# A change to a kernel

A Trainium2 kernel in raw Bass. Each change is traced through the code before it is run; then its result is given, and at the end why.

## The inputs

From the reference program:

~~~python
D_MODEL = 1024
BATCH = 1
SEQ = 512
DEPTH = 1
D_MIX = D_MODEL
D_LRU = D_MIX // 2
D_CONV = D_MIX - D_LRU
LRU_HEADS = 8
LRU_HEAD_DIM = D_LRU // LRU_HEADS
LRU_CONV_WIDTH = 4
LRU_C = 8.0
LRU_A_MIN = 0.9
LRU_A_MAX = 0.999
CONV_GROUPS = 8
CONV_GROUP_DIM = D_CONV // CONV_GROUPS
CONF_KERNEL = 31
PEER_HEADS = 8
PEER_N_KEYS = 128
PEER_N_EXPERTS = PEER_N_KEYS ** 2
PEER_D_QUERY = 256
PEER_HALF = PEER_D_QUERY // 2
PEER_TOPK = 16
PEER_BLOCK = 128
EPS = 1e-6
DEPTH_2 = 2
N_A_LAYERS = (DEPTH_2 + 1) // 2
N_B_LAYERS = DEPTH_2 - N_A_LAYERS
HEAD_DIM = 64
N_HEADS = D_MODEL // HEAD_DIM
N_KV = 4
GQA_R = N_HEADS // N_KV
KV_DIM = N_KV * HEAD_DIM
NUM_BUCKETS = 32
MAX_DISTANCE = 2048
CMP_BLOCK = 32
CMP_STRIDE = 16
CMP_HIDDEN = 256
SEL_BLOCK = 64
SEL_TOPN = 8
SEL_Q_CHUNK = 16
FORCE_BONUS = 100.0
WIN = 256
BAND_BLOCK = 128
DILATIONS = ((128, 1), (512, 4), (2048, 16))
N_DIL = len(DILATIONS)
FFN_HIDDEN = -(-8 * D_MODEL // (3 * 256)) * 256
RMS_EPS = 1e-6
def setup_inputs(seed=0):
    out = dict(first_inputs(seed))
    for name, value in second_inputs(seed + 1).items():
        if name != "x":
            out[name + "_2"] = value
    return out
def setup_inputs(seed=0):
    import zlib
    import numpy as np
    out = dict(_drawn_inputs(seed))
    spreads = {}
    factors = {'lru_b_rg': 6.112,
     'lru_b_ig': 5.395,
     'beta_lru': 2.999,
     'beta_conv': 2.772,
     'a_b_gate_2': 3.275,
     'a_pe_k_2': 8.0,
     'kv_norm_2': 4.103}
    for name, (base, spread) in spreads.items():
        noise = np.random.default_rng([zlib.crc32(name.encode()), seed]).standard_normal(out[name].shape)
        drawn = base * np.exp(spread * noise) if base else spread * noise
        out[name] = __import__('jax').numpy.asarray(drawn.astype(out[name].dtype))
    for name, factor in factors.items():
        out[name] = (out[name] * factor).astype(out[name].dtype)
    return out
~~~

## The kernel

This version passes the check below. Parts that the changes do not touch are left out, as marked.

~~~python
from contextlib import ExitStack
import numpy as np
import concourse.bass as bass
from concourse import mybir
P = 128
ALU = mybir.AluOpType
ACT = mybir.ActivationFunctionType
F32 = mybir.dt.float32
F32R = mybir.dt.float32r
I32 = mybir.dt.int32
U32 = mybir.dt.uint32
AX_X = mybir.AxisListType.X
T = 512
TT = T // P
D = 1024
DK = D // P
# ... lines 17 to 20 left out
PH, NKEY, TOPK = 8, 128, 16
SLOTS = PH * TOPK
HP = 2 * PH
NH, DH, NKV = 16, 64, 4
GR = NH // NKV
FK = 2816 // P
NBUCKET = 32
NCMP = (T - 32) // 16 + 1
CMP_POS = 32
# ... lines 30 to 46 left out
VEC = {}
_at = 0
for _name, _n in (("mix_g", DK), ("lru_w", LRU_TAPS * LK), ("lru_b", LK), ("b_rg", 2 * LK), ("b_ig", 2 * LK),
                  ("lam", 2 * LK), ("conf_w", CONF_TAPS * LK), ("conf_b", LK), ("conf_g", LK), ("conf_nb", LK),
                  ("beta_lru", LK), ("beta_conv", LK), ("ffn_g", DK), ("fin1_g", DK), ("a_mix_g", DK),
                  ("b_mix_g", DK), ("a_ffn_g", DK), ("b_ffn_g", DK), ("kv_g", DK), ("fin2_g", DK)):
    VEC[_name] = _at
# ... lines 54 to 60 stand in the diff
_u = _o = 0
for _name, _n, _k in STREAM:
    FIRST_UNIT[_name], FIRST_TILE[_name] = _u, _o
    _u += _n
    _o += _n // 2 if _k == 11 else _n
ARENA = 32000
# ... lines 67 to 80 stand in the diff
class Steps:
    def __init__(self, eng, sem):
        self.eng, self.sem, self.base, self.k = eng, sem, 0, 0
    def do(self, ins):
        ins.then_inc(self.sem, 1)
# ... lines 86 to 94 left out
        self.s, self.start, self.end, self.per = steps, start, end, per
    def __enter__(self):
        self.before = self.s.base, self.s.k
# ... lines 98 to 105 left out
def program(nc, t):
    with ExitStack() as ctx:
        def sb(name, shape, dtype=F32):
            return ctx.enter_context(nc.sbuf_tensor(name, shape, dtype))
        def sem(name):
            return ctx.enter_context(nc.semaphore(name))
        ps = ctx.enter_context(nc.psum_tensor("ps", [P, 8, 512], F32))
# ... lines 113 to 116 left out
        sq = sb("sq", [P, DK, T])
        rstd = sb("rstd", [P, T])
        std = sb("std", [P, T])
        ring = sb("ring", [P, RING, 11 * P])
        vec = sb("vec", [P, NVEC])
        consts = sb("consts", [P, NCONST])
        held = sb("held", [P, 7])
        in_gain, first_gain2 = sb("in_gain", [P, DK]), sb("first_gain2", [P, DK])
# ... lines 125 to 129 left out
        arena = sb("arena", [P, ARENA])
        rows_dram = nc.dram_tensor("bias_rows", (NH, ROWLEN), F32).ap()
        ident = consts[:, 0:P]
# ... lines 133 to 136 left out
        eps = consts[:, 4 * P + TOPK:4 * P + TOPK + 1]
        flip = consts[:, 4 * P + TOPK + 1:5 * P + TOPK + 1]
        center = consts[:, 5 * P + TOPK + 1:]
        class Region:
            def __init__(self, at=0):
                self.at = at
            def take(self, *shape):
                size = int(np.prod(shape))
                ap = arena[:, self.at:self.at + size]
                self.at += size
                assert self.at <= ARENA, self.at
                names = "abcd"[:len(shape)]
                if len(shape) > 1:
                    ap = ap.rearrange(f"p ({' '.join(names)}) -> p {' '.join(names)}",
                                      **dict(zip(names[:-1], shape[:-1])))
                return ap
# ... lines 153 to 160 left out
        def bank(b):
            return ps[:, b, :]
# ... lines 163 to 179 left out
        low = e.take(4, 2 * D)
        qT = low[:, 3, :].rearrange("p (a b) -> p a b", b=T)
        q_first = low[:, 3, :].rearrange("p (a b) -> p a b", b=P)
        skT = e.take(HP, NKEY)
# ... lines 184 to 204 left out
        proj = a.take(20, T)
        vtok = a.take(2, TT, 256)
        hg = a.take(2, 2, 2, 2 * NCMP)
# ... lines 208 to 233 stand in the diff
        n_hi, n_lo = rounded("n_hi", n_at, DK, T), rounded("n_lo", sq_at, DK, T)
        at = [arena_at + 4 * f.at + 4 * x for x in (0, FK * T)] + [arena_at + 4 * (ARENA - 11 * P * x) for x in (4, 2)]
# ... lines 236 to 255 left out
        w_landed = [sem(f"w_landed{j}") for j in range(RING)]
        unit_done = sem("unit_done")
        tile_drained = sem("tile_drained")
        split_hi, split_lo = sem("split_hi"), sem("split_lo")
        n_split_hi, n_split_lo = sem("n_split_hi"), sem("n_split_lo")
        square_ready, square_added, mean_done, root_done = (sem(x) for x in (
            "square_ready", "square_added", "mean_done", "root_done"))
# ... lines 263 to 269 stand in the diff
        sigb_ready, glu_ready, xc_ready = sem("sigb_ready"), sem("glu_ready"), sem("xc_ready")
        gates_ready, gates_read, a_ready, w_ready, root_ready = (sem(x) for x in (
# ... lines 272 to 284 left out
        def stream(pe, name, rhs):
            _, units, kt = next(s for s in STREAM if s[0] == name)
# ... lines 287 to 304 left out
        def split_rests(pool, name):
            _, units, kt = next(s for s in STREAM if s[0] == name)
            with pool.Fori(0, units // RING) as i:
                for j in range(RING):
                    pool.wait_ge(split_hi, split_units[name] + RING * i + j + 1)
                    pool.tensor_tensor(w_lo[:, j % 2, 0:kt * P], ring[:, j, 0:kt * P], w_hi[:, j % 2, 0:kt * P],
                                       ALU.subtract).then_inc(split_lo, 1)
        def act_stage(act, name, feed=(), first=None, drain=None, unroll=False):
            _, units, kt = next(s for s in STREAM if s[0] == name)
            u0, rounds = FIRST_UNIT[name], units // RING
            def hi(i, no):
                j = no % RING
                act.wait_ge(w_landed[j], 16 * (u0 // RING + 1 + i + no // RING))
                act.wait_ge(unit_done, u0 + RING * i + no - 1)
                act.copy(w_hi[:, j % 2, 0:kt * P], ring[:, j, 0:kt * P]).then_inc(split_hi, 1)
            def body(i, drain, last=False):
                for j in range(RING):
                    if not last or j + 2 < RING:
                        hi(i, j + 2)
                    if drain:
                        drain(i, j)
            for x in range(2):
                if feed:
                    feed[x]()
                hi(0, x)
            if feed:
                feed[2]()
            body(0, first)
            if unroll:
                for i in range(1, rounds - 1):
                    body(i, drain)
            else:
# ... lines 337 to 343 stand in the diff
        def split_high(act, name, k):
            act.activation(n_hi[:, k, :], hs[k], ACT.Copy, scale=GAIN[name][:, k:k + 1]).then_inc(n_split_hi, 1)
        def split_low(dve, name, k):
            dve.wait_ge(n_split_hi, split_tiles[name] + k + 1)
            dve.scalar_tensor_tensor(out=n_lo[:, k, :], in0=hs[k], scalar=GAIN[name][:, k:k + 1], in1=n_hi[:, k, :],
                                     op0=ALU.mult, op1=ALU.subtract).then_inc(n_split_lo, 1)
# ... lines 350 to 376 left out
        def split_unit(pe, name, i, j, hi, lo, first=None, read=None):
            _, units, kt = next(s for s in STREAM if s[0] == name)
            o0, c0, two = FIRST_TILE[name], split_units[name], kt == 11
            if two and j % 2 == 0:
                pe.wait_ge(tile_drained, o0 + 2 * i + j // 2 - 1)
            elif not two:
                wait_tile(pe, o0 + RING * i + j)
            pe.wait_ge(split_lo, c0 + RING * i + j + 1)
            passes = [(k, w, r) for k in range(kt) for w, r in ((w_hi, hi), (w_hi, lo), (w_lo, hi))]
            if first:
                passes = ([(k, w, hi) for k in range(kt) for w in (w_hi, w_lo)] + [(k, w_hi, lo) for k in range(kt)])
            for no, (k, w, r) in enumerate(passes):
                x, cols = k + kt * (j % 2) if two else k, slice(k * P, (k + 1) * P)
                if first and w is w_hi:
                    pe.wait_ge(n_split_hi if r is hi else n_split_lo, split_tiles[first] + k + 1)
                mm = pe.matmul(bank(j // 2 if two else j), w[:, j % 2, cols], r[:, x, :],
                               start=no == 0 and not (two and j % 2),
                               stop=no == len(passes) - 1 and not (two and not j % 2))
                if read and no % 3 == 2 and k < kt - 1:
                    mm.then_inc(read, 1)
            mm.then_inc(unit_done, 1)
        def stream_split(pe, name, hi, lo, start=0, end=None):
            _, units, kt = next(s for s in STREAM if s[0] == name)
            with pe.Fori(start, units // RING if end is None else end) as i:
                for j in range(RING):
                    split_unit(pe, name, i, j, hi, lo)
        def unit_full(eng, name, i, j):
            eng.wait_ge(unit_done, FIRST_UNIT[name] + RING * i + j + 1)
        def add_residual(dve, name, ks=range(DK)):
# ... lines 406 to 427 left out
        ex_ready, ex_done, ids_ready = (sem(x) for x in ("ex_ready", "ex_done", "ids_ready"))
        uv_landed = [sem(f"uv_landed{p}") for p in range(ALL_PAIRS)]
        dots_ready, gel_ready, diag_ready, uv_used = (sem(x) for x in ("dots_ready", "gel_ready", "diag_ready", "uv_used"))
        acc_ready = sem("acc_ready")
        acc_turned, peer_added = sem("acc_turned"), sem("peer_added")
# ... lines 433 to 440 stand in the diff
        REST_FROM, REST_TO = 5, 63
        QUERY_STEPS = HP * DK
        def query_steps(no):
            if not REST_FROM <= no < REST_TO:
# ... lines 445 to 450 stand in the diff
        ALL_SCORES = PH + 2 * PH
        def place_of(no):
# ... lines 453 to 464 stand in the diff
                if x == 0:
                    pe.wait_ge(tile_drained, QO - 1 if hd < 2 else QO + 2 * (hd - 1))
                pe.wait_ge(w_landed[u % RING], 16 * ((QU + u) // RING + 1))
                for k in range(DK):
                    if u == 0:
                        pe.wait_ge(ffn_ready, k + 1)
                    mm = pe.matmul(ps[:, 2 + hd % 2, P * x:P * x + P], ring[:, u % RING, k * P:(k + 1) * P], n[:, k, 0:P],
# ... lines 472 to 539 left out
            def turn_sum(tt):
                for q in range(2):
# ... lines 542 to 544 left out
                    for j in range(4):
                        tr = pe.transpose(ps[:, 5 + q, P * j:P * j + P], acc[q][:, P * j:P * j + P], ident)
                    tr.then_inc(acc_turned, 1)
            def bias_row(c):
                if c == 0:
                    pe.wait_ge(rel_in, 16)
                    pe.wait_ge(rel_neg, 1)
                pe.wait_ge(onehot_in, 16 * (c // 4 + 1))
# ... lines 553 to 560 stand in the diff
                    bias_row(BIAS_AT.index(no))
                if no < HP - 2 * HEADS_FIRST:
# ... lines 563 to 565 left out
                for step in query_steps(no):
                    rest_query(*divmod(step, DK))
# ... lines 568 to 578 stand in the diff
                act.wait_ge(peer_added, 2 * (TT - 1))
            if k >= 2:
                act.wait_ge(square_added, x - 3)
            dst = sums_a[:, 2 + which if k else which, 0:EARLY]
            if which:
                act.activation(dst, h[:, k, 0:EARLY], ACT.Square, scale=col("fin1_g", k)).then_inc(square_ready, 1)
# ... lines 585 to 595 left out
        def peer_act(act):
# ... lines 597 to 643 left out
            def gelu(no):
# ... lines 645 to 647 left out
                act.activation(gel[:, p, :], dots[:, p, :], ACT.Gelu_apprx_tanh,
                               scale=tok_scale[:, tt:tt + 1]).then_inc(gel_ready, 1)
            def keep_row(c):
                act.wait_ge(row_ready, c + 1)
# ... lines 652 to 658 stand in the diff
                    size = min(HALF_ROWS, ROWLEN - HALF_ROWS * x)
                    act.dma_start(rows_dram[:, HALF_ROWS * x:HALF_ROWS * x + size],
                                  rowbuf[0:NH, 0:size]).then_inc(rows_stored, 16)
            def keep_sum(tt):
                for q in range(2):
                    act.wait_ge(uv_used, TILE_GROUPS * (tt + 1))
# ... lines 665 to 670 stand in the diff
                if no in (4, 6):
                    keep_first_scores(HEADS_FIRST + no // 2 - 2)
# ... lines 673 to 677 left out
                    keep_rest_scores(REST_SCORES[no - 1])
                if hd + 2 < TT * ROUNDS and g == 4:
# ... lines 680 to 685 stand in the diff
                    keep_row(BIAS_AT.index(no - 1))
            keep_sum(TT - 1)
        def retrieve(dve, step, tt, i):
            dve.wait_ge(scores_drained, i + 1 if tt == 0 else PH + 2 * (i + 1))
# ... lines 690 to 770 left out
        def peer_dve(dve, step):
# ... lines 772 to 777 left out
            def add_sum(tt):
                for q in range(2):
                    dve.wait_ge(acc_turned, 2 * tt + q + 1)
                    part = h[:, 4 * q:4 * q + 4, P * tt:P * tt + P]
                    dve.tensor_tensor(part, ps[:, 5 + q, :].rearrange("p (a b) -> p a b", a=4), part,
                                      ALU.add).then_inc(peer_added, 1)
            for no in range(ALL_GROUPS):
                tt, hd, g = no // TILE_GROUPS, no // GROUPS, no % GROUPS
                dot_products(dve, no)
                if hd + 2 < TT * ROUNDS:
                    if g == 0:
                        parts = retrieve(dve, step, *divmod(hd + 2, ROUNDS))
                    next(parts)
# ... lines 791 to 797 stand in the diff
            early_add(dve, 2 * DK - 1)
            add_sum(TT - 1)
        def peer_pool(pool):
            pool.wait_ge(ylru_ready, LK)
            pool.dma_start(skT, t["sub_keys"]).then_inc(sk_in, 16)
            def gather(no):
# ... lines 804 to 809 left out
                if no % GROUPS == 0:
                    pool.wait_ge(ids_ready, no // GROUPS + 1)
                for r in range(PAIR):
                    pool.indirect_dma_start(uvrow[p][r], None, t["peer_uv"],
                                            bass.IndirectOffsetOnAxis(ap=expert_id[:, tt, slot + r:slot + r + 1], axis=0)
# ... lines 815 to 828 stand in the diff
            for j in range(RING):
                split_unit(pe, f"{l}_up", 0, j, n_hi, n_lo, first=None if j else f"{l}_ffn")
# ... lines 831 to 833 left out
            pe.wait_ge(tile_drained, FIRST_TILE[f"{l}_up"] + 2 * FK)
# ... lines 835 to 1136 left out
        def attn_tables(sp, L):
# ... lines 1138 to 1140 left out
            for it in range(8):
# ... lines 1142 to 1144 left out
                if L is LA:
                    sp.dma_start(tabA[:, x, :, 0:512], toeplitz(head, "sel", 512)).then_inc(L.tab_in[x], 16)
                    sp.dma_start(tabA[:, x, :, 512:896], toeplitz(head, "win", 384)).then_inc(L.tab_in[x], 16)
                else:
                    sp.dma_start(tabB0[x], toeplitz(head, "dil0", 256)).then_inc(L.tab_in[x], 16)
                    sp.dma_start(tabB[:, x, :, 0:512], toeplitz(head, "dil1", 512)).then_inc(L.tab_in[x], 16)
                    sp.dma_start(tabB[:, x, :, 512:1024], toeplitz(head, "dil2", 512)).then_inc(L.tab_in[x], 16)
        wg_in, w1_in, w2_in, pe_in, tcmp_in = (sem(x) for x in ("wg_in", "w1_in", "w2_in", "pe_in", "tcmp_in"))
        gl_ready, gl_biased, gate_ready, vt_turned, vt_copied, cin_ready, hc_ready, hg_ready, cmp_ready, cmp_copied = (
# ... lines 1154 to 1173 stand in the diff
            if scale is None:
                dve.tensor_tensor(to.rearrange("p o t -> p (o t)"), bank(j), rstd[:, :], ALU.mult).then_inc(tile_drained, 1)
            else:
                src, by = (x.rearrange("p (a t) -> p a t", a=TT)[:, :, ::-1] for x in (bank(j), rstd[:, :]))
                dve.scalar_tensor_tensor(out=to.rearrange("p o (a t) -> p (o a) t", a=TT), in0=src, scalar=scale, in1=by,
                                         op0=ALU.mult, op1=ALU.mult).then_inc(tile_drained, 1)
        def drain_units(dve, name, dst, start, end, scale=None):
# ... lines 1181 to 1216 stand in the diff
                for tile in range(2):
                    pe.matmul(ps[64 * half:64 * half + 64, 4, 0:62], w2[:, 0, tile, :], hg[:, 0, tile, half, :],
                              start=tile == 0, stop=tile == 1)
            for g in range(NKV):
                u, half = divmod(g, 2)
                for tile in range(2):
                    mm = pe.matmul(ps[0:NCMP, 5, 64 * g:64 * g + 64], hg[:, 1, tile, half, NCMP * u:NCMP * u + NCMP],
                                   w2[:, 1, tile, :], start=tile == 0, stop=tile == 1)
            mm.then_inc(cmp_ready, 1)
            pe.wait_ge(gate_ready, 1)
            pe.wait_ge(vt_copied, 4)
# ... lines 1228 to 1266 stand in the diff
            step.settle()
            step.do(dve.tensor_tensor(last, last, spread(first_gain2[:, :], P), ALU.mult))
            step.settle()
            dve.tensor_reduce(sums_a[:, 1, EARLY:T], last.rearrange("p k t -> p t k"), AX_X, ALU.add).then_inc(square_added, 1)
            first_rstd, ratio = sums_a[:, 2, :], sums_a[:, 3, :]
            dve.wait_ge(root_done, MEANS["a_mix"])
# ... lines 1273 to 1276 left out
            dve.wait_ge(mean_done, MEANS["a_mix"] + 1)
            dve.tensor_tensor(ratio, ratio, bank(5), ALU.mult).then_inc(ratio_ready, 1)
            dve.wait_ge(root_done, MEANS["a_mix"] + 1)
            step.do(dve.reciprocal(rstd[:, :], std[:, :]))
# ... lines 1281 to 1290 stand in the diff
                    for ab in range(2):
                        ins = dve.tensor_tensor(
                            cin[64 * ab:64 * ab + 64, kv, 2 * (g % 2) + g // 2, :].rearrange("p (b c) -> p b c", c=16),
# ... lines 1294 to 1325 stand in the diff
            for x in range(8):
# ... lines 1327 to 1333 stand in the diff
                split_unit(pe, "kv", 0, j, n_hi, n_lo, first=None if j else "kv")
                if j == 0:
# ... lines 1336 to 1341 left out
            pe.wait_ge(tile_drained, FIRST_TILE["kv"] + 12)
            turn_values(pe, kvB, (6, 8, 10), 3, vt_turned_b, vt_copied_b)
            stream_split(pe, "b_q", n_hi, n_lo, start=1)
            pe.wait_ge(tile_drained, FIRST_TILE["b_q"] + 24)
# ... lines 1346 to 1384 left out
            pool.wait_ge(tile_drained, FIRST_TILE["b_q"] + 24)
# ... lines 1386 to 1390 left out
        def _(sp):
            def load_x(k):
                sp.dma_start(h[:, 2 * k:2 * k + 2, :], t["x"][:, 2 * k:2 * k + 2, :]).then_inc(x_in[k], 16)
            for name, units, kt in STREAM:
                u0 = FIRST_UNIT[name]
                if name == "a_out":
                    layer_a_sp(sp)
# ... lines 1398 to 1404 stand in the diff
                            sp.wait_ge(row_ready, 4)
# ... lines 1406 to 1412 stand in the diff
                    sp.dma_start(ring[:, j, 0:kt * P],
                                 t[name][bass.ds(RING * i + j, 1)].rearrange("u p c -> p (u c)")).then_inc(w_landed[j], 16)
# ... lines 1415 to 1422 left out
                if name == "w_out":
                    for j in range(RING):
                        load(0, j, False)
                    for j in range(RING):
# ... lines 1427 to 1437 stand in the diff
                        load(i, j, False)
            for k in range(0, DK, 2):
                sp.wait_ge(n_ready, k + 1)
                sp.dma_start(t["out"][:, k:k + 1, :], n[:, k:k + 1, :]).then_inc(out_done, 16)
            sp.wait_ge(out_done, 16 * DK)
        @block.tensor
        def _(pe):
            def project(u):
# ... lines 1446 to 1448 left out
                for k in range(DK):
                    if u == 0:
                        pe.wait_ge(mix_ready, k + 1)
                    mm = pe.matmul(bank(u % RING), ring[:, u % RING, k * P:(k + 1) * P], ns[k], start=k == 0, stop=k == DK - 1)
# ... lines 1453 to 1500 left out
                    wait_tile(pe, FIRST_TILE["w_out"] + u)
# ... lines 1502 to 1824 left out
                dve.wait_ge(tile_drained, FIRST_TILE["w_out"] + k + 1)
# ... lines 1826 to 1879 left out
def units(w, order=None):
    w = np.asarray(w)
    k, o = w.shape[0] // P, w.shape[1] // P
    u = w.reshape(k, P, o, P).transpose(2, 1, 0, 3).reshape(o, P, k * P)
    return np.ascontiguousarray(u if order is None else u[list(order)])
def columns(v):
    return np.asarray(v).reshape(-1, P).T
def paired(w, axis):
    w = np.moveaxis(np.asarray(w), axis, 0)
    w = w.reshape(2, 2, GR, DH, *w.shape[1:])
    w = w.transpose(0, 2, 1, 3, *range(4, w.ndim)).reshape(NH * DH, *w.shape[4:])
    return np.moveaxis(w, 0, axis)
# ... lines 1892 to 1899 left out
        cols = at + np.arange(len(d))
# ... lines 1901 to 1921 left out
def layout(i):
    g = {k: np.asarray(v) for k, v in i.items()}
    vec = [g["mix_norm_g"][0], g["lru_conv_w"][0], g["lru_conv_b"][0], g["lru_b_rg"][0], g["lru_b_ig"][0],
           g["lru_lambda"][0], g["conf_conv_w"][0], g["conf_conv_b"][0], g["conf_norm_g"][0], g["conf_norm_b"][0],
           g["beta_lru"][0], g["beta_conv"][0], g["ffn_norm_g"][0], g["final_norm_g"], g["norm_mix_2"][0],
           g["norm_mix_2"][1], g["norm_ffn_2"][0], g["norm_ffn_2"][1], g["kv_norm_2"], g["final_norm_2"]]
    gw = np.stack([g["lru_w_rg"][0], g["lru_w_ig"][0]], 1).reshape(2, 2, LK, 2, 64, 64)
    gw = gw.transpose(3, 4, 0, 1, 2, 5).reshape(2, 64, 4 * LK, 64)
    a_in = g["a_w_in_2"][0]
# ... lines 1931 to 1941 left out
    return {
# ... lines 1943 to 1946 left out
        "w_in": units(g["w_in"][0], in_order),
        "w_out": out_halves(units(g["w_out"][0])),
# ... lines 1949 to 1955 stand in the diff
                                   .transpose(1, 3, 0, 2, 4).reshape(P, 2, CMP_POS // 2, 256)),
        "w2": np.ascontiguousarray(np.stack([g["a_w2_k_2"][0], g["a_w2_v_2"][0]]).reshape(2, 2, P, DH)
# ... lines 1958 to 1976 left out
~~~

## The check

Each version is built for the chip and then run in the instruction-level simulator with its race detector on. The run must end, and the outputs must be finite and agree with the reference within bounds. A version can fail by a data race, a semaphore race, a deadlock, NaN or inf, wrong values, a read of memory that it has not written, or a refusal by the build. The simulator fills memory that was never written with NaN and refuses most reads of bytes that still belong to an earlier tile.

## Change 1, to the kernel above

~~~diff
--- before.py
+++ after.py
@@ -54,7 +54,7 @@
     _at += _n
 NVEC = _at
 RING = 4
-STREAM = (("w_in", 16, DK), ("w_out", 8, DK), ("w_q", 32, DK), ("a_in", 20, DK), ("a_out", 8, DK),
+STREAM = (("w_in", 16, DK), ("w_out", 8, DK), ("w_q", 32, DK), ("a_in", 40, DK), ("a_out", 8, DK),
           ("a_up", 44, DK), ("a_down", 16, 11), ("kv", 12, DK), ("b_q", 24, DK), ("b_out", 8, DK),
           ("b_up", 44, DK), ("b_down", 16, 11))
 FIRST_UNIT, FIRST_TILE = {}, {}
@@ -67,14 +67,16 @@
 PAIR = 2
 GROUPS = TOPK // PAIR
 EARLY_PAIRS, ALL_PAIRS = 4, 7
-EARLY_GROUPS = 68
+EARLY_GROUPS, LATE_GROUPS = 68, 176
+IN_ORDER = (8, 9, 10, 11, 14, 15, 18, 19, 12, 13, 16, 17) + tuple(range(8))
+IN_UNITS = len(IN_ORDER)
 DIAGS = 4
 POOL_TAPS = (15, 15, 12, 4)
 PRODS = 4
 HALF_ROWS = 2048
 NROWCHUNK = -(-ROWLEN // 512)
 NCONST = 6 * P + TOPK + 1
-SPLIT = (("a_in", "a_mix"), ("a_up", "a_ffn"), ("a_down", None), ("kv", "kv"), ("b_q", "b_mix"),
+SPLIT = (("a_up", "a_ffn"), ("a_down", None), ("kv", "kv"), ("b_q", "b_mix"),
          ("b_up", "b_ffn"), ("b_down", None))
 def spread(ap, n):
     return ap.unsqueeze(len(ap.shape)).broadcast_to(list(ap.shape) + [n])
@@ -208,26 +210,31 @@
         kcmp = a.take(2, NCMP)
         vcmp = a.take(256)
         gateA = a.take(TT, 3 * NH)
-        w2 = a.take(2, 2, DH)
-        pe2 = a.take(2, CMP_POS)
-        wg = a.take(DK, 3 * NH)
         after = a.at
-        w1 = a.take(2, CMP_POS // 2, 256)
-        cin = a.take(2, NKV, NCMP * 16)
+        small = sq[:, 0:2, :].rearrange("p a b -> p (a b)")
+        wg = small[:, 0:3 * NH * DK].rearrange("p (a b) -> p a b", a=DK)
+        pe2 = small[:, 384:448].rearrange("p (a b) -> p a b", a=2)
+        w2 = small[:, 448:704].rearrange("p (a b c) -> p a b c", a=2, b=2)
+        relb = small[:, 704:704 + NH]
+        early = Region(20 * T)
+        in_early = [early.take(T - P) for _ in range(15)]
+        in_early += [Region(ARENA - (T - P)).take(T - P)] + [ring[:, j, D:D + T - P] for j in range(RING)]
+        assert e.at <= ARENA - (T - P)
+        wide = Region(early.at)
+        w1 = wide.take(2, CMP_POS // 2, 256)
+        cin = wide.take(2, NKV, NCMP * 16)
         a2 = Region(after)
         pA, ptA = a2.take(3, 2 * 928), a2.take(2, 16 * P)
         mxA, denA, invA = a2.take(3, 2, 3), a2.take(3, 2, 3), a2.take(3, 2, 3)
-        assert max(a.at, a2.at) <= ARENA - 4 * 11 * P
-        assert after <= 14000
-        relb = Region(14000).take(NH)
-        tail = Region(28 * T)
-        onehot, rowbuf = tail.take(HALF_ROWS), tail.take(HALF_ROWS)
-        tabA = Region(ARENA - 4 * 11 * P).take(2, 2, 896)
+        onehot, rowbuf = low[:, 3, :], skT.rearrange("p a b -> p (a b)")
+        tables = Region(ARENA - 4 * 896)
+        assert max(a2.at, wide.at) <= tables.at
+        tabA = tables.take(2, 2, 896)
         attn = sq
         f = Region()
         scaled, silu, gated = f.take(2, T), f.take(2, T), f.take(2, T)
         sums_f = arena[:, 0:3 * T].rearrange("p (a b) -> p a b", a=3)
-        sums_a = arena[:, 20 * T:24 * T].rearrange("p (a b) -> p a b", a=4)
+        sums_a = sq[:, 2:6, :]
         def rounded(name, at, *shape):
             assert at % 32 == 0
             return nc.alloc_sbuf_tensor_at(name, [P, *shape], F32R, offset=at)
@@ -263,7 +270,7 @@
         in_gain_ready, ratio_ready, turned_rstd, kv_read, wg_scaled = (sem(x) for x in (
             "in_gain_ready", "ratio_ready", "turned_rstd", "kv_read", "wg_scaled"))
         gated_ready, hid_hi_ready, hid_ready = sem("gated_ready"), sem("hid_hi_ready"), sem("hid_ready")
-        fin_ready, n_ready = sem("fin_ready"), sem("n_ready")
+        fin_ready, n_ready, in_ready = sem("fin_ready"), sem("n_ready"), sem("in_ready")
         dve_step, act_step = sem("dve_step"), sem("act_step")
         rel_neg, row_ready, row_copied, rows_stored = sem("rel_neg"), sem("row_ready"), sem("row_copied"), sem("rows_stored")
         gw_zero, gb_in = sem("gw_zero"), sem("gb_in")
@@ -337,7 +344,7 @@
                 with act.Fori(1, rounds - 1) as i:
                     body(i, drain)
             body(rounds - 1, drain, last=True)
-        GAIN = {"a_mix": in_gain, **{x: vec[:, VEC[x + "_g"]:VEC[x + "_g"] + DK] for x in ("a_ffn", "kv", "b_mix", "b_ffn")}}
+        GAIN = {x: vec[:, VEC[x + "_g"]:VEC[x + "_g"] + DK] for x in ("a_ffn", "kv", "b_mix", "b_ffn")}
         SQUARES = {"a_mix": 0, "a_ffn": 17, "kv": 25, "b_ffn": 33, "fin2": 41}
         ADDS = {"a_mix": 0, "a_ffn": 15, "kv": 22, "b_ffn": 29, "fin2": 36}
         MEANS = {"mix": 1, "conv": 2, "lru": 3, "tok": 4, "a_mix": 5, "a_ffn": 7, "kv": 8, "b_ffn": 9, "fin2": 10}
@@ -433,8 +440,14 @@
         ROUNDS = PH
         TILE_GROUPS = ROUNDS * GROUPS
         ALL_GROUPS = TT * TILE_GROUPS
-        LOOKUPS_DONE = ALL_GROUPS - 2 * GROUPS
-        BIAS_AT = [ALL_GROUPS - x for x in (13, 12, 11, 10, 7, 6, 5, 4)]
+        LAST_TILE = ALL_GROUPS - TILE_GROUPS
+        BIAS_AT = [LATE_GROUPS + x for x in (4, 5, 6, 7, 10, 11, 12, 13)]
+        GATE_AT = {LAST_TILE - 48 + x: (x // 2, x % 2) for x in range(4)}
+        GATE_AT.update({LAST_TILE + 8 + x: (2, x) for x in range(2)})
+        WG_AT = LAST_TILE - 96
+        RHS_AT = LAST_TILE + 8
+        IN_FROM, IN_TO = LAST_TILE + 10, ALL_GROUPS - 1
+        AU, AO = FIRST_UNIT["a_in"], FIRST_TILE["a_in"]
         QU, QO = FIRST_UNIT["w_q"], FIRST_TILE["w_q"]
         REST_U, REST_O = QU + HP, QO + HP
         HEADS_FIRST = 6
@@ -445,6 +458,12 @@
                 return range(0)
             per = REST_TO - REST_FROM
             return range(QUERY_STEPS * (no - REST_FROM) // per, QUERY_STEPS * (no - REST_FROM + 1) // per)
+        def in_steps(no):
+            if not IN_FROM <= no < IN_TO:
+                return range(0)
+            per = IN_TO - IN_FROM
+            return range(IN_UNITS * DK * (no - IN_FROM) // per, IN_UNITS * DK * (no - IN_FROM + 1) // per)
+        KEEP_IN = {no + 1: step // DK for no in range(ALL_GROUPS) for step in in_steps(no) if step % DK == DK - 1}
         query_group = {step: no for no in range(REST_TO) for step in query_steps(no)}
         KEEP_QUERY = {query_group[DK * u + DK - 1] + 1: u for u in range(HP)}
         REST_SCORES = {query_group[2 * DK * hd + 2 * DK - 1] + 2: hd for hd in range(PH)}
@@ -453,12 +472,20 @@
             tt, x = divmod(no, TILE_GROUPS)
             return tt, x * PAIR
         def pair_of(no):
-            return no % EARLY_PAIRS if no < EARLY_GROUPS else (no - EARLY_GROUPS + EARLY_PAIRS) % ALL_PAIRS
+            if EARLY_GROUPS <= no < LATE_GROUPS:
+                return (no - EARLY_GROUPS + EARLY_PAIRS) % ALL_PAIRS
+            return no % EARLY_PAIRS
         last_use, landings = {}, []
         for no in range(ALL_GROUPS):
             before = last_use.get(pair_of(no))
             last_use[pair_of(no)] = no
             landings.append((before, 1 if before is None else landings[before][1] + 1))
+        EARLY = P * (TT - 1)
+        def gate_logits(pe, tt, ks):
+            for k in ks:
+                mm = pe.matmul(ps[:, 7, 48 * tt:48 * tt + 48], h[:, k, P * tt:P * tt + P], wg[:, k, :],
+                               start=k == 0, stop=k == DK - 1)
+            return mm
         def peer_pe(pe):
             def first_query(u):
                 hd, x = divmod(u, 2)
@@ -553,8 +580,18 @@
                 if c >= 2:
                     pe.wait_ge(row_copied, c - 1)
                 w = min(512, ROWLEN - 512 * c)
-                pe.matmul(ps[0:NH, 4 + 3 * (c % 2), 0:w], relb[0:NBUCKET + 1, :],
+                pe.matmul(ps[0:NH, 4 + c % 2, 0:w], relb[0:NBUCKET + 1, :],
                           onehot[0:NBUCKET + 1, 512 * (c % 4):512 * (c % 4) + w], start=True, stop=True).then_inc(row_ready, 1)
+            def early_in(p, k):
+                if k == 0:
+                    pe.wait_ge(tile_drained, AO + p - 1)
+                    pe.wait_ge(w_landed[p % RING], 16 * ((AU + p) // RING + 1))
+                if p == 0:
+                    pe.wait_ge(in_ready, k + 1)
+                mm = pe.matmul(ps[:, p % 2, 0:EARLY], ring[:, p % RING, k * P:(k + 1) * P], n[:, k, 0:EARLY],
+                               start=k == 0, stop=k == DK - 1)
+                if k == DK - 1:
+                    mm.then_inc(unit_done, 1)
             for no in range(ALL_GROUPS):
                 weighted_rows(no)
                 if no in BIAS_AT:
@@ -568,11 +605,18 @@
                 if no in REST_SCORES:
                     rest_scores(REST_SCORES[no])
                 if no >= TILE_GROUPS and no % TILE_GROUPS == 5:
+                    if no > LAST_TILE:
+                        pe.wait_ge(row_copied, NROWCHUNK)
                     turn_sum(no // TILE_GROUPS - 1)
+                if no in GATE_AT:
+                    tt, part = GATE_AT[no]
+                    pe.wait_ge(wg_scaled, 1)
+                    pe.wait_ge(peer_added, 2 * (tt + 1))
+                    gate_logits(pe, tt, range(4 * part, 4 * part + 4))
+                for step in in_steps(no):
+                    early_in(*divmod(step, DK))
             turn_sum(TT - 1)
-            pe.wait_ge(row_copied, NROWCHUNK)
         SUMS_FROM = ALL_GROUPS - 2 * DK
-        EARLY = P * (TT - 1)
         def early_square(act, x):
             k, which = divmod(x, 2)
             if x == 0:
@@ -652,7 +696,7 @@
                 if c == 4:
                     act.wait_ge(rows_stored, 16)
                 w, x = min(512, ROWLEN - 512 * c), c // 4
-                act.mul(rowbuf[0:NH, 512 * (c % 4):512 * (c % 4) + w], ps[0:NH, 4 + 3 * (c % 2), 0:w],
+                act.mul(rowbuf[0:NH, 512 * (c % 4):512 * (c % 4) + w], ps[0:NH, 4 + c % 2, 0:w],
                         -1.0).then_inc(row_copied, 1)
                 if c in (3, NROWCHUNK - 1):
                     act.wait_ge(row_copied, c + 1)
@@ -665,6 +709,14 @@
                     if tt:
                         act.wait_ge(acc_turned, 2 * tt)
                     act.copy(acc[q], bank(2 * (tt % 2) + q)).then_inc(acc_ready, 1)
+            def early_rhs(k):
+                act.wait_ge(peer_added, 2 * (TT - 1))
+                act.wait_ge(uv_used, last_use[5] + 1)
+                act.activation(n[:, k, 0:EARLY], h[:, k, 0:EARLY], ACT.Copy,
+                               scale=in_gain[:, k:k + 1]).then_inc(in_ready, 1)
+            def keep_early_in(p):
+                act.wait_ge(unit_done, AU + p + 1)
+                act.copy(in_early[p], ps[:, p % 2, 0:EARLY]).then_inc(tile_drained, 1)
             for no in range(ALL_GROUPS):
                 gelu(no)
                 hd, g = divmod(no, GROUPS)
@@ -680,6 +732,11 @@
                     exps(hd + 2)
                 if no >= TILE_GROUPS and no % TILE_GROUPS == 3:
                     keep_sum(no // TILE_GROUPS - 1)
+                if RHS_AT <= no < RHS_AT + 4:
+                    for k in range(2 * (no - RHS_AT), 2 * (no - RHS_AT) + 2):
+                        early_rhs(k)
+                if no in KEEP_IN:
+                    keep_early_in(KEEP_IN[no])
                 if no >= SUMS_FROM:
                     early_square(act, no - SUMS_FROM)
                 if no - 1 in BIAS_AT:
@@ -791,7 +848,7 @@
                 weights(dve, no)
                 if tt and no % TILE_GROUPS == 7:
                     add_sum(tt - 1)
-                if no == LOOKUPS_DONE:
+                if no == LATE_GROUPS:
                     dve.memset(relb[NBUCKET:NBUCKET + 1, :], NEG).then_inc(rel_neg, 1)
                 if no > SUMS_FROM:
                     early_add(dve, no - 1 - SUMS_FROM)
@@ -815,14 +872,14 @@
                                             ).then_inc(uv_landed[p], 16)
             for no in range(ALL_GROUPS):
                 gather(no)
-                if no == ALL_GROUPS - TILE_GROUPS + GROUPS:
+                if no == WG_AT:
                     pool.dma_start(wg, t["a_gate"]).then_inc(wg_in, 16)
                     pool.dma_start(pe2, t["pe"]).then_inc(pe_in, 16)
                     pool.dma_start(w2, t["w2"]).then_inc(w2_in, 16)
-            pool.wait_ge(wg_in, 16)
-            pool.wait_ge(in_gain_ready, 1)
-            for k in range(DK):
-                pool.tensor_scalar(wg[:, k, :], wg[:, k, :], in_gain[:, k:k + 1], None, ALU.mult).then_inc(wg_scaled, 1)
+                if no == WG_AT + GROUPS:
+                    pool.wait_ge(wg_in, 16)
+                    pool.wait_ge(in_gain_ready, 1)
+                    pool.tensor_tensor(wg, wg, spread(in_gain[:, :], 3 * NH), ALU.mult).then_inc(wg_scaled, 1)
         silu_ready = {x: sem(f"silu_ready_{x}") for x in "ab"}
         def swiglu_pe(pe, l):
             x = "ab".index(l)
@@ -1154,20 +1211,20 @@
             sem(x) for x in ("gl_ready", "gl_biased", "gate_ready", "vt_turned", "vt_copied", "cin_ready", "hc_ready",
                              "hg_ready", "cmp_ready", "cmp_copied"))
         vt_turned_b, vt_copied_b, gate_flipped = sem("vt_turned_b"), sem("vt_copied_b"), sem("gate_flipped")
-        def turn_values(pe, src, first, groups, turned, copied):
+        def turn_values(pe, src, first, groups, turned, copied, banks=(6, 7)):
             for q in range(2 * groups):
                 x, tp = divmod(q, 2)
                 if q >= 2:
                     pe.wait_ge(copied, q - 1)
                 for j in range(4):
                     tt, gp = 2 * tp + j // 2, j % 2
-                    tr = pe.transpose(ps[:, 6 + q % 2, P * j:P * j + P], src[:, first[x] + gp, P * tt:P * tt + P], ident)
+                    tr = pe.transpose(ps[:, banks[q % 2], P * j:P * j + P], src[:, first[x] + gp, P * tt:P * tt + P], ident)
                 tr.then_inc(turned, 1)
-        def copy_values(dve, dst, groups, turned, copied):
+        def copy_values(dve, dst, groups, turned, copied, banks=(6, 7)):
             for q in range(2 * groups):
                 x, tp = divmod(q, 2)
                 dve.wait_ge(turned, q + 1)
-                dve.tensor_copy(dst[:, x, 2 * tp:2 * tp + 2, :], bank(6 + q % 2)).then_inc(copied, 1)
+                dve.tensor_copy(dst[:, x, 2 * tp:2 * tp + 2, :], bank(banks[q % 2])).then_inc(copied, 1)
         def drain_unit(dve, name, dst, i, j, scale=None):
             unit_full(dve, name, i, j)
             to = dst[:, bass.ds(RING * i + j, 1), :]
@@ -1181,36 +1238,43 @@
             with dve.Fori(start, end) as i:
                 for j in range(RING):
                     drain_unit(dve, name, dst, i, j, scale)
+        IN_BANKS = (0, 1, 2, 3, 6)
+        def last_columns(p):
+            return ps[:, IN_BANKS[p // 4], P * (p % 4):P * (p % 4) + P]
+        def hidden(kv, tile):
+            at = NKV * NCMP * tile
+            return ps[:, 4 * kv, at:at + NKV * NCMP]
         def layer_a_pe(pe):
-            for j in range(RING):
-                split_unit(pe, "a_in", 0, j, n_hi, n_lo, first=None if j else "a_mix")
-                if j == 0:
+            pe.wait_ge(peer_added, 2 * TT)
+            gate_logits(pe, TT - 1, range(DK)).then_inc(gl_ready, 1)
+            pe.wait_ge(in_ready, DK + 1)
+            pe.wait_ge(tile_drained, AO + IN_UNITS)
+            for p in range(IN_UNITS):
+                pe.wait_ge(w_landed[p % RING], 16 * ((AU + IN_UNITS + p) // RING + 1))
+                for k in range(DK):
+                    mm = pe.matmul(last_columns(p), ring[:, p % RING, k * P:(k + 1) * P], n[:, k, EARLY:T],
+                                   start=k == 0, stop=k == DK - 1)
+                mm.then_inc(unit_done, 1)
+                if p == 5:
                     pe.wait_ge(square_added, ADDS["a_ffn"])
                     for x in range(2):
                         pe.matmul(bank(4 + x), ones_d, sums_a[:, x, :], start=True, stop=True).then_inc(mean_done, 1)
-            pe.wait_ge(wg_scaled, DK)
-            for tt in range(TT):
-                for k in range(DK):
-                    mm = pe.matmul(ps[:, 6, 48 * tt:48 * tt + 48], h[:, k, P * tt:P * tt + P], wg[:, k, :],
-                                   start=k == 0, stop=k == DK - 1)
-            mm.then_inc(gl_ready, 1)
-            stream_split(pe, "a_in", n_hi, n_lo, start=1)
-            pe.wait_ge(tile_drained, FIRST_TILE["a_in"] + 1)
+            pe.wait_ge(tile_drained, AO + IN_UNITS + 1)
             for tt in range(TT):
                 tr = pe.transpose(ps[:, 5, P * tt:P * tt + P], rstd[:, P * tt:P * tt + P], ident)
             tr.then_inc(turned_rstd, 1)
-            pe.wait_ge(gl_biased, 1)
-            pe.wait_ge(tile_drained, FIRST_TILE["a_in"] + 20)
-            turn_values(pe, proj, (14, 18), 2, vt_turned, vt_copied)
             pe.wait_ge(w1_in, 16)
             for kv in range(2):
                 pe.wait_ge(cin_ready, kv + 1)
                 for tile in range(2):
                     for p in range(CMP_POS // 2):
-                        mm = pe.matmul(ps[:, 2 * kv + tile, 0:NKV * NCMP], w1[:, kv, p, P * tile:P * tile + P],
+                        mm = pe.matmul(hidden(kv, tile), w1[:, kv, p, P * tile:P * tile + P],
                                        cin[:, kv, :, p:p + 16 * (NCMP - 1) + 1:16], start=p == 0,
                                        stop=p == CMP_POS // 2 - 1)
                     mm.then_inc(hc_ready, 1)
+            pe.wait_ge(tile_drained, AO + IN_UNITS + 12)
+            turn_values(pe, proj, (14, 18), 2, vt_turned, vt_copied, (1, 2))
+            pe.wait_ge(gl_biased, 1)
             pe.wait_ge(w2_in, 16)
             pe.wait_ge(hg_ready, 4)
             for half in range(2):
@@ -1228,39 +1292,34 @@
             pe.matmul(ps[:, 7, 0:TT * 48], flip, gateA.rearrange("p a b -> p (a b)"), start=True,
                       stop=True).then_inc(gate_flipped, 1)
             pe.wait_ge(cmp_copied, 2)
+            pe.wait_ge(tile_drained, AO + 2 * IN_UNITS)
             attn_pe(pe, LA)
             pe.wait_ge(LA.o_drained, 8)
             stream(pe, "a_out", [attn[:, k, :] for k in range(DK)])
         def layer_a_act(act):
-            def first(ks):
-                for k in ks:
-                    act.wait_ge(peer_added, 2 * (TT - 1) + 1 + k // 4)
-                    split_high(act, "a_mix", k)
-            def last_squares():
-                act.wait_ge(square_added, 2 * DK - 2)
-                act.activation(sums_a[:, 2:4, :].rearrange("p a b -> p (a b)").rearrange("p (k t) -> p k t", k=DK),
-                               h[:, :, EARLY:T], ACT.Square).then_inc(square_ready, 1)
-                act.wait_ge(mean_done, MEANS["a_mix"])
-                act.activation(std[:, :], bank(4), ACT.Sqrt, bias=eps).then_inc(root_done, 1)
-            def second_root(i, j):
-                if j == 0:
-                    act.wait_ge(ratio_ready, 1)
-                    act.activation(std[:, :], sums_a[:, 3, :], ACT.Sqrt, bias=eps).then_inc(root_done, 1)
-            act_stage(act, "a_in", (lambda: first([0]), lambda: first(range(1, DK)), last_squares), second_root)
+            act.wait_ge(square_added, 2 * DK - 2)
+            act.wait_ge(peer_added, 2 * TT)
+            act.activation(sums_a[:, 2:4, :].rearrange("p a b -> p (a b)").rearrange("p (k t) -> p k t", k=DK),
+                           h[:, :, EARLY:T], ACT.Square).then_inc(square_ready, 1)
+            act.wait_ge(mean_done, MEANS["a_mix"])
+            act.activation(std[:, :], bank(4), ACT.Sqrt, bias=eps).then_inc(root_done, 1)
+            act.wait_ge(ratio_ready, 1)
+            act.activation(std[:, :], sums_a[:, 3, :], ACT.Sqrt, bias=eps).then_inc(root_done, 1)
             act.wait_ge(gl_biased, 1)
             act.activation(gateA, gateA, ACT.Sigmoid).then_inc(gate_ready, 1)
+            act.wait_ge(tile_drained, AO + IN_UNITS + 10)
             for kv in range(2):
                 for tile in range(2):
-                    act.wait_ge(hc_ready, 2 * kv + tile + 1)
-                    act.activation(hg[:, kv, tile].rearrange("p a b -> p (a b)"), ps[:, 2 * kv + tile, 0:NKV * NCMP],
+                    act.wait_ge(hc_ready, 2 * kv + 2)
+                    act.activation(hg[:, kv, tile].rearrange("p a b -> p (a b)"), hidden(kv, tile),
                                    ACT.Gelu_apprx_tanh).then_inc(hg_ready, 1)
             act.wait_ge(cmp_ready, 1)
             act.copy(kcmp, ps[:, 4, 0:62]).then_inc(cmp_copied, 1)
             act.copy(vcmp[0:NCMP, :], ps[0:NCMP, 5, 0:256]).then_inc(cmp_copied, 1)
             attn_act(act, LA)
         def layer_a_dve(dve, step):
-            for k in range(DK):
-                split_low(dve, "a_mix", k)
+            dve.wait_ge(peer_added, 2 * TT)
+            dve.tensor_tensor(n[:, :, EARLY:T], h[:, :, EARLY:T], spread(in_gain[:, :], P), ALU.mult).then_inc(in_ready, 1)
             dve.wait_ge(square_ready, SQUARES["a_ffn"])
             last = sums_a[:, 2:4, :].rearrange("p a b -> p (a b)").rearrange("p (k t) -> p k t", k=DK)
             step.do(dve.tensor_reduce(sums_a[:, 0, EARLY:T], last.rearrange("p k t -> p t k"), AX_X, ALU.add))
@@ -1281,10 +1340,25 @@
             step.settle()
             step.do(dve.tensor_tensor(rstd[:, :], rstd[:, :], first_rstd, ALU.mult))
             step.settle()
-            drain_units(dve, "a_in", proj, 0, 2, -DH ** -0.5)
-            drain_units(dve, "a_in", proj, 2, 3)
+            dve.wait_ge(rows_stored, 32)
+            dve.wait_ge(tile_drained, AO + IN_UNITS)
+            def drain_in(p):
+                u = IN_ORDER[p]
+                for cols, src in ((slice(0, EARLY), in_early[p]), (slice(EARLY, T), last_columns(p))):
+                    to, by = proj[:, u, cols], rstd[:, cols]
+                    if src is not in_early[p]:
+                        dve.wait_ge(unit_done, AU + IN_UNITS + 4 * (p // 4) + 4)
+                    if u < 8:
+                        to = to.rearrange("p (a t) -> p a t", t=P)
+                        src, by = (x.rearrange("p (a t) -> p a t", t=P)[:, :, ::-1] for x in (src, by))
+                        ins = dve.scalar_tensor_tensor(out=to, in0=src, scalar=-DH ** -0.5, in1=by, op0=ALU.mult, op1=ALU.mult)
+                    else:
+                        ins = dve.tensor_tensor(to, src, by, ALU.mult)
+                ins.then_inc(tile_drained, 1)
+            for p in range(4):
+                drain_in(p)
             dve.wait_ge(pe_in, 16)
-            dve.wait_ge(tile_drained, FIRST_TILE["a_in"] + 12)
+            dve.wait_ge(tile_drained, AO + IN_UNITS + 4)
             for kv in range(2):
                 for g in range(NKV):
                     rows = slice(64 * (g % 2), 64 * (g % 2) + 64)
@@ -1294,32 +1368,30 @@
                             proj[rows, 8 + 2 * kv + g // 2, 16 * ab:16 * ab + 16 * NCMP].rearrange("p (b c) -> p b c", c=16),
                             pe2[rows, kv, 16 * ab:16 * ab + 16].unsqueeze(1).broadcast_to([64, NCMP, 16]), ALU.add)
                 ins.then_inc(cin_ready, 1)
-            drain_units(dve, "a_in", proj, 3, 4)
+            for p in range(4, IN_UNITS):
+                drain_in(p)
             dve.wait_ge(gl_ready, 1)
             for k in range(DK):
                 step.do(dve.scalar_tensor_tensor(out=hs[k], in0=hs[k], scalar=col("fin1_g", k), in1=first_rstd,
                                                  op0=ALU.mult, op1=ALU.mult))
             step.settle()
-            drain_units(dve, "a_in", proj, 4, 5)
             dve.wait_ge(turned_rstd, 1)
             step.do(dve.tensor_copy(rstd_tok[:, :], ps[:, 5, 0:T:P]))
             step.settle()
             dve.wait_ge(gb_in, 16)
             for tt in range(TT):
-                ins = dve.scalar_tensor_tensor(out=gateA[:, tt, :], in0=ps[:, 6, 48 * tt:48 * tt + 48],
+                ins = dve.scalar_tensor_tensor(out=gateA[:, tt, :], in0=ps[:, 7, 48 * tt:48 * tt + 48],
                                                scalar=rstd_tok[:, tt:tt + 1], in1=gate_bias[:, :], op0=ALU.mult, op1=ALU.add)
             ins.then_inc(gl_biased, 1)
-            copy_values(dve, vtok, 2, vt_turned, vt_copied)
+            copy_values(dve, vtok, 2, vt_turned, vt_copied, (1, 2))
             dve.wait_ge(gate_flipped, 1)
             step.do(dve.tensor_copy(gateA.rearrange("p a b -> p (a b)"), ps[:, 7, 0:TT * 48]))
             step.settle()
             dve.wait_ge(tcmp_in, 128)
             attn_dve(dve, step, LA)
         def layer_a_pool(pool):
-            pool.wait_ge(peer_added, 2 * TT)
-            pool.wait_ge(rows_stored, 32)
+            pool.wait_ge(uv_used, ALL_GROUPS)
             pool.dma_start(w1, t["w1"]).then_inc(w1_in, 16)
-            split_rests(pool, "a_in")
             attn_pool(pool, LA)
         def layer_a_sp(sp):
             sp.wait_ge(rows_stored, 32)
@@ -1327,7 +1399,7 @@
                 src = bass.AP(tensor=rows_dram.tensor, offset=ROW_AT["cmp"] + x,
                               ap=[[CMP_LEN, 16], [ROWLEN, NH], [1, CMP_COLS]])
                 sp.dma_start(tcmp[16 * x:16 * x + 16, :, :], src).then_inc(tcmp_in, 16)
-            sp.wait_ge(unit_done, FIRST_UNIT["a_in"] + 20)
+            sp.wait_ge(tile_drained, AO + 2 * IN_UNITS)
             attn_tables(sp, LA)
         def layer_b_pe(pe):
             for j in range(RING):
@@ -1398,7 +1470,7 @@
                 if name == "b_out":
                     layer_b_sp(sp)
                 if name == "a_in":
-                    sp.wait_ge(ids_ready, TT * PH)
+                    sp.wait_ge(uv_used, last_use[4] + 1)
                     sp.dma_start(relb[0:NBUCKET, :], t["rel_bias_2"]).then_inc(rel_in, 16)
                     for x in range(2):
                         if x:
@@ -1406,7 +1478,7 @@
                         size = min(HALF_ROWS, ROWLEN - HALF_ROWS * x)
                         sp.dma_start(onehot[0:NBUCKET + 1, 0:size],
                                      t["onehot"][:, HALF_ROWS * x:HALF_ROWS * x + size]).then_inc(onehot_in, 16)
-                    sp.wait_ge(uv_used, ALL_GROUPS)
+                    sp.wait_ge(uv_used, last_use[6] + 1)
                 def load(i, j, first, past=0):
                     if not first:
                         sp.wait_ge(unit_done, u0 + past + RING * i + j - RING + 1)
@@ -1427,11 +1499,11 @@
                         sp.wait_ge(half_done, j + 1)
                         load(1, j, True)
                     continue
-                if name == "w_q":
+                if name in ("w_q", "a_in"):
                     for part in range(2):
-                        with sp.Fori(0, HP // RING) as i:
+                        with sp.Fori(0, units // 2 // RING) as i:
                             for j in range(RING):
-                                load(i, j, False, HP * part)
+                                load(i, j, False, units // 2 * part)
                     continue
                 with sp.Fori(1 if u0 == 0 else 0, units // RING) as i:
                     for j in range(RING):
@@ -1949,7 +2021,7 @@
         "w_q": units(g["peer_w_q"][0]),
         "sub_keys": np.ascontiguousarray(g["peer_sub_keys"][0].transpose(3, 0, 1, 2).reshape(P, HP, NKEY)),
         "peer_uv": np.ascontiguousarray(np.concatenate([g["peer_u"][0], g["peer_v"][0]], 1)),
-        "a_in": units(np.concatenate([paired(a_in[:, :D], 1), a_in[:, D:D + 1536]], 1)),
+        "a_in": units(np.concatenate([paired(a_in[:, :D], 1), a_in[:, D:D + 1536]], 1), IN_ORDER),
         "a_gate": np.ascontiguousarray(a_in[:, D + 1536:].reshape(DK, P, 3 * NH).transpose(1, 0, 2)),
         "pe": np.ascontiguousarray(np.stack([np.tile(g["a_pe_k_2"][0].T, (2, 1)), np.tile(g["a_pe_v_2"][0].T, (2, 1))], 1)),
         "w1": np.ascontiguousarray(np.stack([g["a_w1_k_2"][0], g["a_w1_v_2"][0]]).reshape(2, 2, CMP_POS // 2, DH, 256)
~~~

### Trace

1. Hunks, in order.
 - `STREAM` gives `a_in` 40 units, and `SPLIT` loses `a_in`.
 - `LATE_GROUPS = 176`, `IN_ORDER` and `IN_UNITS = 20` are new.
 - Layout: `wg`, `pe2`, `w2`, `relb` go to `sq[:, 0:2]`, and `sums_a` to `sq[:, 2:6]`. `in_early` is new, and `w1`, `cin`, `onehot`, `rowbuf`, `tabA` move.
 - `in_ready` is new; `GAIN` loses `a_mix`.
 - Peer schedule: `BIAS_AT`, `GATE_AT`, `in_steps`, `KEEP_IN`, `pair_of`.
 - PE: rows use banks 4 and 5, `early_in` banks 0 and 1, gate logits bank 7.
 - Act gets `early_rhs` and `keep_early_in`; DVE's memset moves to 176; Pool loads `wg` at 96.
 - Layer A is rewritten in PE, Act, DVE and Pool; SP loads `a_in` in two passes; the host orders `a_in`.

2. Counts. `ALL_GROUPS` = 4·64 = 256 and `LAST_TILE` = 192. `BIAS_AT` = 180..183, 186..189. Gate parts fall at 144..147 and 200, 201. `IN_FROM` = 202, `IN_TO` = 255, so 160 steps go over 53 groups. `AU` = 56, a multiple of 4. Early units give `unit_done` +20 and `tile_drained` +20 on Act; late units give +20 each again. Both sum to the 40 in `STREAM`. SP does 2·5·4 = 40 loads, reading `t["a_in"]` unit `RING*i+j` from 0..19 twice. The host array has 2560/128 = 20 units. These counts agree.

3. Do the gather slots survive the return to four pairs? For 68..175 the pair is `(no-64) % 7`: 173 gives 4, 174 gives 5, 175 gives 6. So `last_use[4..6]` = 173, 174, 175, and 176 takes pair 0, last used at 169. `landings` is computed from the same function, so the DMA counts follow.

4. Can `early_in` hang? At 202 PE runs steps 0..2 and needs `in_ready` 3. Act issues k=2,3 at group 201. At 204 steps 6..8 need `in_ready` 8, issued at 203. Act's `early_rhs` needs `peer_added` 6, from DVE's `add_sum(2)` at 199. That needs `turn_sum(2)` at PE 197, which needs `row_copied`, whose last copy Act makes at 190. Unit p waits for `AO + p - 1`, so unit p-2 is copied. Steps 157..159 run at 254 and `KEEP_IN` copies unit 19 at 255. No cycle appears.

5. PSUM in the peer stage. Tile 2 sums occupy banks 0 and 1 (`2*(tt%2)+q`); Act copies them at 195 and PE passes `acc_ready`/`peer_added` conditions before 202, by `in_ready`. Tile 3 uses banks 2 and 3. Row bank 5 is shared with `turn_sum`: its tile 1 content is drained because PE waited `peer_added` 4 at group 146. The tile 2 turn waits `row_copied`. Bank 7 holds one unfinished gate group at a time; later starts clear bits over the bank but not finished data, as the Trainium skill's PSUM page says. Unprinted PE helpers could also use banks 4 or 7, but query and score work scheduled by `REST_TO` ends near 65.

6. Is the new `sq` use safe during the peer stage? `wg` is written from group 96, `relb` around 174. PE reads `wg` only after `wg_scaled`, and Pool scales after `wg_in` and `in_gain_ready`. The spread of [P,8] to [P,8,48] matches `wg`, all in SBUF. `n_lo` shares `sq`, but `a_in` no longer splits, so its first use is `a_up`. Whether a peer scratch lies in `sq`, and when `in_gain_ready` fires, stand in left-out lines; nothing printed shows a conflict.

7. Arena and ring. `in_early` covers 10240..16000, 31616..32000 and ring columns 1024..1408. A kt=8 load touches columns 0..1023 only, so the a_in loads miss it. `w1` is 16000..24192 and `cin` 3968 more, to 28160; `tables` starts at 28416. `onehot` is `low[:, 3]` and `rowbuf` `skT`, 6144..10240. SP waits pair 4's last use before filling `onehot`, and DVE waits `rows_stored` 32 before writing `proj` there. `tabA` covers `in_early[15]`, and its DMA waits `AO + 40`. The other tenants of 10240..16000 in the last tile are in left-out lines.

8. Aliases of `in_early`. `hg` is 12288..12784, inside entries 5 and 6; Act waits `AO + 30`, so p=0..9 are drained. `kcmp` and `vcmp` end at 13102, inside entry 7, also drained. `gateA` and `vtok` are written by DVE after all of its drains. `pA` follows PE's `AO + 40` wait. This closes.

9. Pool drops `peer_added` and `rows_stored` before the `w1` DMA, and waits for `uv_used` 256 instead. `rowbuf` is no longer under `w1`, so `rows_stored` is not needed. Every gathered row has been used by then. `acc` is still written and transposed after that count; if it lay in 16000..24192, a race would follow, but its address is in a left-out line.

10. Layer A's right side. DVE adds to `in_ready` after `peer_added` 8. PE's final turn comes after all `early_in` waits, so eight Act increments precede it. The wait for 9 cannot be met early. DVE writes `n[:, :, 384:512]` after PE's use of pair 5. PE then waits `AO + 20` before overwriting banks 0 and 1; bank 6 is free by `peer_added` 8.

11. Draining. `last_columns(0..3)` share bank 0, and DVE waits `AU + 24` before reading, so PE is out of that bank. The same holds for p=16..19 in bank 6 with `AU + 40`. `IN_ORDER[0:4]` = 8..11, exactly the K/V units `cin` reads after `AO + 24`. Units 14, 15, 18, 19 are p=4..7, and `turn_values` waits `AO + 32`, so banks 1 and 2 are drained too.

12. Compression banks. `hidden(0, ·)` is bank 0, drained before `cin_ready`; Act waits both tiles (`2*kv+2`), so PE is not writing the bank it reads. Bank 4's mean was read before `rstd`, hence before `cin`. Bank 5 holds the turned `rstd`; PE rewrites it after `gl_biased`. PE's `turn_values` stalls on `vt_copied` until DVE finishes `gl_biased`, which depends only on `gl_ready` and `turned_rstd`, both issued earlier. No deadlock.

13. Does scaling `hs` spoil a reader? `gl_ready` covers the gate matmuls, `square_ready` the last squares, and `AO + 20` the Act right-hand side. The reversed views use a=3 and a=1 with t=128, matching a reversal within each 128-column block.

14. Weighing: no printed line leads to a failure. The riskiest new access is the `w1` DMA into 16000..24192 with `peer_added` gone; `pool.wait_ge(uv_used, ALL_GROUPS)` closes it for gathered rows, while the place of `acc` stays unseen. Next are the unseen tenants of `sq`. The forecast is a pass, with a race as the main alternative.

Verdict before the run: it passes the check (chance of passing: 69 in 100).

### Result

The version passed the check.

## Why change 1 passed

A near version failed with a data race:

~~~text
PsumBankConflict: PSUM bank conflict (core 0): DVE READ(ps) and the earlier PE WRITE(ps) both use PSUM bank 1, partitions 0-31, and nothing orders them: the earlier instruction is PE instruction #1897 and engine DVE is only synchronized with PE instructions through #1881.
Prior Instruction I-3233 :  PE Matmult out=[dt.float32@ps_set+896:[[4096, 128], [1, 128]]] in=[dt.float32@n_set+3968:[[4096, 128], [1, 128]], dt.float32@ring_set+5120:[[5632, 128], [1, 128]]] start_tensor_calc=False stop_tensor_calc=True tile_size=(128, 128) tile_position=(0, 0)  update:S[unit_done]++1
[cut]
~~~

From that version to this one:

~~~diff
--- before.py
+++ after.py
@@ -1243,6 +1243,6 @@
             return ps[:, IN_BANKS[p // 4], P * (p % 4):P * (p % 4) + P]
         def hidden(kv, tile):
-            at = NKV * NCMP * (2 * kv + tile)
-            return ps[:, 0, at:at + NKV * NCMP]
+            at = NKV * NCMP * tile
+            return ps[:, 4 * kv, at:at + NKV * NCMP]
         def layer_a_pe(pe):
             pe.wait_ge(peer_added, 2 * TT)
@@ -1311,5 +1311,5 @@
             for kv in range(2):
                 for tile in range(2):
-                    act.wait_ge(hc_ready, 2 * kv + tile + 1)
+                    act.wait_ge(hc_ready, 2 * kv + 2)
                     act.activation(hg[:, kv, tile].rearrange("p a b -> p (a b)"), hidden(kv, tile),
                                    ACT.Gelu_apprx_tanh).then_inc(hg_ready, 1)
@@ -1348,5 +1348,5 @@
                     to, by = proj[:, u, cols], rstd[:, cols]
                     if src is not in_early[p]:
-                        dve.wait_ge(unit_done, AU + IN_UNITS + p + 1)
+                        dve.wait_ge(unit_done, AU + IN_UNITS + 4 * (p // 4) + 4)
                     if u < 8:
                         to = to.rearrange("p (a t) -> p a t", t=P)
~~~

The easiest place to break is `drain_in`: DVE reads late `a_in` columns while PE still fills the same PSUM bank. `last_columns(p)` packs four units per bank through `IN_BANKS[p // 4]`, so a wait for unit p alone leaves PE writing beside it. This version waits `unit_done, AU + IN_UNITS + 4 * (p // 4) + 4`, which covers the whole bank: `AU + 24` for p=0..3 and `AU + 28` for p=4..7.

The near version waited `AU + IN_UNITS + p + 1`. Its message names the PE write at `ps_set+896`, bank 1 column 384, which is p=7. `n_set+3968` and `ring_set+5120` agree, with k=7 and ring slot 3. The DVE read is likely p=4. DVE was ordered only through PE #1881, and #1897 lies 16 later, which fits the second mean matmul followed by all of p=6 and p=7. That also explains why bank 0 was not reported: `rstd` depends on the means issued after p=5, so p=0..3 were already complete.

The rule, from the message and the Trainium skill's PSUM page, is that two engines on one bank and quadrant need ordering, even at disjoint columns. The skill adds that such overlap raises `PSUM_COLLISION` on the chip.

The trace in hindsight. Step 11 decided it: it found that `last_columns(0..3)` share bank 0 and that `AU + 24` takes PE out of the bank, and it applied the same rule to bank 6 with `AU + 40`.

Step 4 is false in "steps 157..159 run at 254": 160·52//53 is 156, so the range is 156..159. The conclusion stands.

Step 12 is incomplete in "depends only on `gl_ready` and `turned_rstd`": DVE also runs `dve.wait_ge(gb_in, 16)` before it writes `gateA`. The load behind `gb_in` is in left-out lines, and the run ended, so "no deadlock" stands.

Steps 5, 6, 7 and 9 rested partly on left-out lines: the unprinted PE helpers, other tenants of `sq` and the arena, and the place of `acc`. The pass settles these doubts for the simulator run only; chip behaviour is not run.

To carry over. When several matmul outputs are packed into one PSUM bank and quadrant, PE writes them without waiting for the drains, and another engine drains them one by one, check that each drain waits for the last write PE makes to that bank in the batch, not merely for its own unit.
